# A change to a kernel

A Trainium2 kernel in raw Bass. Each change is traced through the code before it is run; then its result is given, and at the end why.

## The inputs

From the reference program:

~~~python
D_MODEL = 1024
BATCH = 1
SEQ = 2048
DEPTH = 1
CHUNK = 64
N_META = 16
HEAD_DIM = 64
A_HEADS = 8
A_KV_HEADS = 2
A_WINDOW = 128
A_WINDOW_CHUNKS = A_WINDOW // CHUNK
B_HEADS = 8
B_KV_RANK = 128
IDX_HEADS = 8
IDX_DIM = 64
TOPK_MAX = 256
B_Q_BLOCK = 64
D_FF = -(-8 * D_MODEL // (3 * 256)) * 256
DEEPNORM_ALPHA = (2 * DEPTH) ** 0.25
DEEPNORM_BETA = (8 * DEPTH) ** -0.25
A_Q = A_HEADS * HEAD_DIM
A_KV = A_KV_HEADS * HEAD_DIM
B_Q = B_HEADS * HEAD_DIM
IN_COLS = (A_Q, A_KV, A_KV, B_Q, B_KV_RANK, IDX_HEADS * IDX_DIM, IDX_DIM, IDX_HEADS, 2 * D_MODEL)
IN_WIDTH = sum(IN_COLS)
kernel_name = "hybrid_swa_sink_dsa_gated_deepnorm"
_drawn_inputs = setup_inputs
def setup_inputs(seed: int = 0) -> dict:
    key = jax.random.key(seed)
    ks = jax.random.split(key, 24)
    def nrm(k, shape, scale):
        return jax.random.normal(k, shape, jnp.float32) * scale
    beta = DEEPNORM_BETA
    return {
        "x": nrm(ks[0], (BATCH, SEQ, D_MODEL), 1.0),
        "meta_tokens": nrm(ks[1], (N_META, D_MODEL), 1.0),
        "ln0_g": 1.0 + nrm(ks[2], (D_MODEL,), 0.02),
        "ln0_b": nrm(ks[3], (D_MODEL,), 0.02),
        "w_in": nrm(ks[4], (DEPTH, D_MODEL, IN_WIDTH), D_MODEL ** -0.5),
        "b_gate": nrm(ks[5], (DEPTH, 2 * D_MODEL), 0.02),
        "kv_norm_g": 1.0 + nrm(ks[6], (DEPTH, B_KV_RANK), 0.02),
        "w_uk": nrm(ks[7], (DEPTH, B_HEADS, B_KV_RANK, HEAD_DIM), B_KV_RANK ** -0.5),
        "w_uv": nrm(ks[8], (DEPTH, B_HEADS, B_KV_RANK, HEAD_DIM), B_KV_RANK ** -0.5),
        "k_idx_g": 1.0 + nrm(ks[9], (DEPTH, IDX_DIM), 0.02),
        "k_idx_b": nrm(ks[10], (DEPTH, IDX_DIM), 0.02),
        "sinks": nrm(ks[11], (DEPTH, A_HEADS), 0.5),
        "w_o_a": nrm(ks[12], (DEPTH, A_Q, D_MODEL), A_Q ** -0.5 * beta),
        "w_o_b": nrm(ks[13], (DEPTH, B_Q, D_MODEL), B_Q ** -0.5 * beta),
        "w_out": nrm(ks[14], (DEPTH, D_MODEL, D_MODEL), D_MODEL ** -0.5 * beta),
        "ln1_g": 1.0 + nrm(ks[15], (DEPTH, D_MODEL), 0.02),
        "ln1_b": nrm(ks[16], (DEPTH, D_MODEL), 0.02),
        "w_ff_gate": nrm(ks[17], (DEPTH, D_MODEL, D_FF), D_MODEL ** -0.5),
        "w_ff_up": nrm(ks[18], (DEPTH, D_MODEL, D_FF), D_MODEL ** -0.5),
        "w_ff_down": nrm(ks[19], (DEPTH, D_FF, D_MODEL), D_FF ** -0.5 * beta),
        "ln2_g": 1.0 + nrm(ks[20], (DEPTH, D_MODEL), 0.02),
        "ln2_b": nrm(ks[21], (DEPTH, D_MODEL), 0.02),
    }
def setup_inputs(seed=0):
    import zlib
    import numpy as np
    out = dict(_drawn_inputs(seed))
    spreads = {}
    factors = {'meta_tokens': 8.0,
     'b_gate': 8.0,
     'kv_norm_g': 8.0,
     'k_idx_g': 5.134,
     'k_idx_b': 6.364,
     'sinks': 8.0,
     'ln1_g': 2.748,
     'ln1_b': 2.729,
     'ln2_g': 2.953,
     'ln2_b': 2.749}
    for name, (base, spread) in spreads.items():
        noise = np.random.default_rng([zlib.crc32(name.encode()), seed]).standard_normal(out[name].shape)
        drawn = base * np.exp(spread * noise) if base else spread * noise
        out[name] = __import__('jax').numpy.asarray(drawn.astype(out[name].dtype))
    for name, factor in factors.items():
        out[name] = (out[name] * factor).astype(out[name].dtype)
    return out
~~~

## The kernel

This version passes the check below. Parts that the changes do not touch are left out, as marked.

~~~python
from contextlib import ExitStack
import concourse.bass as bass
from concourse import mybir
ALU = mybir.AluOpType
ACT = mybir.ActivationFunctionType
AX = mybir.AxisListType.X
F32 = mybir.dt.float32
F32R = mybir.dt.float32r
I32 = mybir.dt.int32
BF16 = mybir.dt.bfloat16
P = 128
D = 1024
KT = D // P
SEQ = 2048
META = 16
L = SEQ + META
CHUNK = 64
HEADS = 8
DH = 64
# ... lines 20 to 22 left out
GROUP = 512
NG = SEQ // GROUP
TPG = GROUP // P
ALPHA = 2.0 ** 0.25
PAD = CHUNK
LP = L + PAD
BIG = 1e37
MARK = -3e38
R_QA, R_KA, R_VA, R_QB, R_CB, R_QI, R_KI, R_WI, R_GATE = 0, 512, 640, 768, 1280, 1408, 1920, 1984, 2048
SPLIT_CHUNKS = 16
GATE_COL = 1992
FIRST_CHUNKS, KEY_CHUNKS = [4, 5, 10, 15, 11, 12, 13, 14], 4
# ... lines 35 to 37 left out
MANTISSA = 23
EXPONENTS = [64, 32, 16, 8, 4, 2, 1]
ROUNDS = len(EXPONENTS) + 1 + MANTISSA
TILES = SEQ // P
STEPS = TILES * HEADS
WH = WA // 2
PT = 4
IDX_AHEAD = 4 * HEADS
LATE = TILES // 2 - 2
LATE_STEPS = {LATE: 37, LATE + 1: 71}
FIRST_STEP, LAST_STEP = -IDX_AHEAD - 7, max(HEADS * (2 * LATE - 2) + 10, STEPS - IDX_AHEAD + 1)
# ... lines 49 to 56 left out
class Scope(ExitStack):
# ... lines 58 to 64 left out
    def sem(self, name):
        self.all_sems.append(self.enter_context(self.nc.semaphore(f"{self.tag}_{name}")))
        return self.all_sems[-1]
# ... lines 68 to 73 left out
def make_identity(nc, pool, ident, ready):
    pool.memset(ident[:, :], 0.0)
    pool.drain()
    pool.affine_select(out=ident[:, :], in_=ident[:, :], compare_op=ALU.not_equal, fill=1.0, base=0,
                       pattern=[[-1, P]], channel_multiplier=1).then_inc(ready, 1)
def width(t):
    return META + P * (t + 1)
def blocks(t):
    many = -(-width(t) // 1024)
# ... lines 83 to 92 stand in the diff
        index = width(m // HEADS) + 200 if 0 <= m < STEPS else 0
        tally = 2 * width(2 * q + 2) + 3200 if 0 <= q < LATE - 1 else 0
# ... lines 95 to 101 stand in the diff
        m = n + IDX_AHEAD + 4
# ... lines 103 to 118 stand in the diff
def pieces_in(n):
    return [divmod(p, KT) for p in PIECE_STEPS.get(n, [])]
def units_in(n):
    return [u for u, c in pieces_in(n) if c == KT - 1]
def units_behind(n, lag):
    return units_in(n - lag) if n - lag < -IDX_AHEAD else units_in(n - lag - 1) if n - lag > -IDX_AHEAD else []
def project_and_select(nc, x, meta_tokens, ln0_g, ln0_b, w_in, b_gate, kv_norm_g, k_idx_g, k_idx_b, h0, proj, v_nat, h_kept, c_kept, dist_kept, late_score, w_uk, wuk_t):
    c_nat_kept, c_hi_kept, c_lo_kept = c_kept
    with Scope(nc, "pj") as s:
        h_hi, h_lo = [s.sb(f"h_hi{u}", [P, KT, GROUP], F32R) for u in range(2)], [s.sb(f"h_lo{u}", [P, KT, GROUP], F32R) for u in range(2)]
        ident = s.sb("ident", [P, P])
        raw = [s.sb(f"raw{u}", [P, KT, P]) for u in range(2)]
        first_hi, first_lo = s.sb("first_hi", [P, KT, P], F32R), s.sb("first_lo", [P, KT, P], F32R)
        id_ready = s.sem("id_ready")
        first_loaded = s.sems("first_loaded")
        of_units = (s.sems("w_loaded"), s.sem("hi_ready"), s.sem("lo_ready"), s.sem("acc_ready"), s.sem("acc_copied"), s.sems("stored", 3), s.sems("h_loaded"),
                    s.sem("g_loaded"), s.sem("key_loaded"), s.sem("nat_ready"), s.sem("square_ready"), s.sem("var_ready"), s.sem("rstd_ready"),
                    s.sem("norm_ready"), s.sem("back_ready"), s.sem("key_hi"), s.sem("key_lo"), s.sem("v_stored"), s.sems("n_stored"), s.sems("c_stored"))
        of_search = (s.sem("iota_ready"), s.sem("scale_ready"), s.sem("wi_loaded"), s.sem("wi_ready"), s.sem("widx_ready"), s.sem("qi_loaded"), s.sem("qi_hi"), s.sem("qi_lo"),
                     s.sem("idx_ready"), s.sem("rel_ready"), s.sem("rel_free"), s.sem("idx_done"), s.sems("count_ready"), s.sems("sign_ready"),
                     s.sems("cand_ready"), s.sems("kth_ready"), s.sem("fix_ready"), s.sem("fix_counted"), s.sem("dist_ready"), s.sem("dist_stored"))
        def columns(chunk):
            first = chunk * P if chunk < SPLIT_CHUNKS else chunk * P - (R_GATE - GATE_COL)
            return w_in[0].rearrange("(k p) c -> p k c", p=P)[:, :, first:first + P]
        with Scope(nc, "ln") as a:
            xt = [a.sb(f"x{u}", [P, D]) for u in range(2)]
            spare = [late_score[1][:, c // 2, c % 2 * D:c % 2 * D + D] for c in range(4)] + [late_score[0][:, c, 0:D] for c in range(2)]
            raws = [t[:, :, :] for t in raw] + [t.rearrange("p (k c) -> p k c", k=KT) for t in spare]
            hm_hi, hm_lo = a.sb("hm_hi", [P, KT, META], F32R), a.sb("hm_lo", [P, KT, META], F32R)
            held_hi = [a.sb(f"held_hi{c}", [P, KT, P], F32R) for c in range(len(FIRST_CHUNKS))]
            held_lo = [a.sb(f"held_lo{c}", [P, KT, P], F32R) for c in range(len(FIRST_CHUNKS))]
            hb = [a.sb(f"h{v}", [P, D]) for v in range(3)]
            gain, shift = a.sb("gain", [P, D]), a.sb("shift", [P, D])
# ... lines 152 to 155 left out
            half_ln = a.sb("half", [P, 1])
            part = [late_score[0][:, c, D:D + GROUP] for c in range(2)] + [wuk_t[:, :, :].rearrange("p j c -> p (j c)")]
# ... lines 158 to 164 stand in the diff
            turned_ready, hi_ready, lo_ready = a.sem("turned_ready"), a.sem("hi_ready"), a.sem("lo_ready")
            held_hi_ready, held_lo_ready = a.sem("held_hi_ready"), a.sem("held_lo_ready")
            acc_ready, acc_copied = a.sem("acc_ready"), a.sem("acc_copied")
            part_stored, kept_stored = a.sems("part_stored", 3), a.sems("kept_stored")
# ... lines 169 to 183 stand in the diff
                return 0 if g == NG else META + g * GROUP
            with nc.Block() as block:
                @block.sync
                def _(sp):
# ... lines 188 to 191 left out
                        sp.dma_start(xt[i % 2][0:n, :], meta_tokens if r is None else x[0, r:r + P, :]).then_inc(x_loaded[i % 2], 16)
                    def store(i):
# ... lines 194 to 199 stand in the diff
                        sp.wait_ge(acc_copied, k + 1)
                        sp.dma_start(proj[row:row + P, col:col + width_of(g)], part[k % 3][:, 0:width_of(g)]).then_inc(part_stored[k % 3], 16)
                    def keep(g):
                        sp.wait_ge(lo_ready, ready_at(g))
# ... lines 204 to 212 stand in the diff
                        sp.dma_start(v_nat[0:PAD, half_cols * 64:half_cols * 64 + 64], zeros[0:PAD, 0:PAD]).then_inc(zero_stored, 16)
                    done = 0
# ... lines 215 to 231 stand in the diff
                            keep(1)
                    for k in range(done, len(SUMS)):
                        store_sum(k)
                    for g in range(2):
                        sp.wait_ge(kept_stored[g], 32)
                    for v in range(3):
                        sp.wait_ge(h_stored[v], 16 * len(range(v, NT, 3)))
                        sp.wait_ge(part_stored[v], 16 * len(range(v, len(SUMS), 3)))
                @block.gpsimd
                def _(pool):
                    make_identity(nc, pool, ident, id_ready)
                    pool.memset(half_ln[:, :], -0.5)
                    pool.memset(zeros[:, 0:PAD], 0.0).then_inc(zero_ready, 1)
# ... lines 245 to 249 left out
                    def add_shift(i):
                        n = TOKENS[i][1]
                        pool.wait_ge(scaled, i + 1)
                        pool.tensor_tensor(hb[i % 3][0:n, :], hb[i % 3][0:n, :], shift[0:n, :], ALU.add).then_inc(h_ready, 1)
                        pool.drain()
# ... lines 255 to 261 stand in the diff
                            pool.wait_ge(held_hi_ready, c + 1)
                            pool.tensor_tensor(held_lo[c][:, :, :], raws[c], f32(held_hi[c][:, :, :]), ALU.subtract).then_inc(held_lo_ready, 1)
                    add_shift(NT - 1)
                    pool.wait_ge(next_hi_ready, 1)
                    pool.tensor_tensor(first_lo[:, :, :], raw[0][:, :, :], f32(first_hi[:, :, :]), ALU.subtract).then_inc(next_lo_ready, 1)
                @block.vector
                def _(dve):
                    def statistics(i):
# ... lines 270 to 279 left out
                        if i >= 3:
# ... lines 281 to 287 stand in the diff
                        n = TOKENS[i][1]
                        dve.wait_ge(hi_ready, i + 1)
                        dve.tensor_tensor(split_of(h_lo, hm_lo, i), turned[i % 2][:, :, 0:n], f32(split_of(h_hi, hm_hi, i)), ALU.subtract).then_inc(lo_ready, 1)
                    for i in range(NT):
# ... lines 292 to 294 left out
                    low_part(NT - 2)
                    low_part(NT - 1)
                @block.tensor
                def _(pe):
# ... lines 299 to 318 left out
                    done = 0
# ... lines 320 to 327 left out
                def _(act):
                    def hold(c):
                        act.wait_ge(w_loaded[c], 16)
                        act.activation(held_hi[c][:, :, :], raws[c], ACT.Copy).then_inc(held_hi_ready, 1)
                    def scale(i):
                        n, u = TOKENS[i][1], i % 2
                        act.wait_ge(centered, i + 1)
                        act.wait_ge(rstd_ready, i + 1)
                        act.activation(hb[i % 3][0:n, :], hb[i % 3][0:n, :], ACT.Copy, scale=rstd[u][0:n, :]).then_inc(scaled, 1)
                    def high_part(i):
                        n, g = TOKENS[i][1], i // TPG
                        act.wait_ge(turned_ready, i + 1)
                        if g in (2, 3):
                            act.wait_ge(acc_ready, NF * (g - 1))
                            act.wait_ge(kept_stored[g - 2], 32)
                        act.activation(split_of(h_hi, hm_hi, i), turned[i % 2][:, :, 0:n], ACT.Copy).then_inc(hi_ready, 1)
                    def copy_sum(k):
                        n = width_of(SUMS[k][0])
                        act.wait_ge(acc_ready, k + 1)
                        if k >= 3:
                            act.wait_ge(part_stored[k % 3], 16 * (k // 3))
# ... lines 349 to 370 stand in the diff
            row = [a.sb(f"row{v}", [P, GROUP]) for v in range(3)]
            bias_rows = a.sb("bias_rows", [SPLIT_CHUNKS, P])
            ki_hi = a.sb("ki_hi", [P, L], F32R)
            kg, bias, stats, mean_var = a.sb("kg", [P, DH]), a.sb("bias", [P, SPLIT_CHUNKS]), a.sb("stats", [P, 6]), a.sb("mv", [P, 2])
            square, var_eps = a.sb("square", [P, 1]), a.sb("ve", [P, 2])
            ki_lo = a.sb("ki_lo", [P, L], F32R)
            kb, rstd, neg_scale, undo = a.sb("kb", [P, DH]), a.sb("rstd", [P, 2]), a.sb("neg_scale", [P, HEADS // 2]), a.sb("undo", [P, 2])
            count, wanted, sign = a.sb("count", [P, 2]), a.sb("wanted", [P, 2]), a.sb("sign", [P, 2])
            cg = a.sb("cg", [P, P])
            cin, kin, vin = a.sb("cin", [P, P]), a.sb("kin", [DH, P]), a.sb("vin", [P, P])
# ... lines 381 to 384 left out
            w_idx = a.sb("w_idx", [P, TILES, HEADS])
# ... lines 386 to 392 left out
            wi_all = dist[0:HEADS, 0:SEQ]
# ... lines 394 to 397 left out
            above, left = a.sb("above", [P, 2]), a.sb("left", [P, 2])
            powers, steps = a.sb("powers", [P, MANTISSA]), a.sb("steps", [P, 2, MANTISSA])
            eights = a.sb("eights", [P, 3, 8])
            half = a.sb("half", [P, 2])
            acc = [a.ps(f"acc{u}", [P, GROUP]) for u in range(2)]
            nat, back = a.ps("nat", [P, 512]), a.ps("back", [P, 512])
# ... lines 404 to 410 left out
            def cuts(t):
                many = 1 if width(t) < 400 else max(2, len(blocks(t)))
# ... lines 413 to 419 left out
            def search_a(n, half):
                q, at = divmod(n + HEADS, 2 * HEADS)
                return (q + 1, 2 * at - 1 + half) if 0 <= q < LATE - 1 else (None, None)
            def search_b(n, half):
                q, at = divmod(n, 2 * HEADS)
# ... lines 425 to 432 left out
            def measured(n):
                if n < HEADS:
                    return {-15: 0, -10: 1}.get(n)
                return n // HEADS + 1 if n % HEADS == 6 and n // HEADS + 1 < 2 * LATE else None
            def flat(tile):
                return tile[:, :, :].rearrange("p k c -> p (k c)")
# ... lines 439 to 445 stand in the diff
                    sp.dma_start(kg[:, :], k_idx_g.to_broadcast([P, DH])).then_inc(g_loaded, 16)
                    sp.dma_start(kb[:, :], k_idx_b.to_broadcast([P, DH])).then_inc(g_loaded, 16)
                    def load_keys(j):
# ... lines 449 to 451 left out
                        for dst, r, rows in ((cin, R_CB, P), (kin, R_KI, DH), (vin, R_VA, P)):
                            sp.dma_start(dst[0:rows, 0:n], proj[r:r + rows, first + PAD:first + PAD + n]).then_inc(key_loaded, 16)
                    def load_weights(k):
                        sp.wait_ge(lo_ready, k - 1)
                        sp.dma_start(raw[k % 2][:, :, :], columns(LOADS[k])).then_inc(w_loaded[k % 2], 16)
# ... lines 457 to 460 left out
                    def load_qi(t):
                        if t:
                            sp.wait_ge(qi_lo, t)
                        cols = slice(t * P + PAD + META, t * P + PAD + META + P)
# ... lines 465 to 470 stand in the diff
                        sp.wait_ge(acc_copied, u + 1)
                        sp.dma_start(proj[chunk * P:chunk * P + P, col:col + GROUP], row[u % 3][:, :]).then_inc(stored[u % 3], 16)
# ... lines 473 to 477 left out
                    def store_natural(j):
                        first, n = KEY_TILES[j]
                        sp.wait_ge(square_ready, j + 1)
                        sp.dma_start(v_nat[first + PAD:first + PAD + n, :], vn[0:n, :]).then_inc(v_stored, 16)
# ... lines 482 to 490 left out
                    for n in range(FIRST_STEP, LAST_STEP + 1):
                        m = n + IDX_AHEAD
                        for u in units_in(n):
# ... lines 494 to 503 stand in the diff
                                store_keys(u - 3)
                            for r in range(2):
# ... lines 506 to 511 stand in the diff
                                sp.sem_clear(sem)
                        if measured(n - 1) is not None:
                            store_distances(measured(n - 1))
                    store_row(len(UNITS) - 1)
                    for v in range(3):
                        sp.wait_ge(stored[v], 16 * len(range(v, len(UNITS), 3)))
# ... lines 518 to 523 left out
                def _(pool):
                    pool.iota(ints, pattern=[[-1, L]], base=META, channel_multiplier=1).then_inc(iota_ready, 1)
# ... lines 526 to 662 left out
                def _(pe):
                    def turn_keys(j):
                        n = KEY_TILES[j][1]
                        if j == 0:
                            pe.wait_ge(widx_ready, 1)
# ... lines 668 to 672 left out
                        pe.transpose(nat[0:n, 0:P], cin[:, 0:n], ident[:, :])
                        pe.transpose(nat[0:n, 2 * P:2 * P + DH], kin[:, 0:n], ident[0:DH, 0:DH])
                        pe.transpose(nat[0:n, P:2 * P], vin[:, 0:n], ident[:, :]).then_inc(nat_ready, 1)
                    def turn_back(j):
                        n = KEY_TILES[j][1]
                        pe.wait_ge(norm_ready, j + 1)
                        if j:
                            pe.wait_ge(key_lo, j)
                        pe.transpose(back[:, 0:n], cn[j % 2][0:n, :], ident[0:n, 0:n])
                        pe.transpose(back[:, P:P + n], kn[j % 2][0:n, :, :].rearrange("p a d -> p (a d)"), ident[0:n, 0:n]).then_inc(back_ready, 1)
                    def piece(u, c):
                        chunk, g, k = UNITS[u]
# ... lines 685 to 692 left out
                        if c == KT - 1:
                            last.then_inc(acc_ready, 1)
                            if u < NK:
# ... lines 696 to 701 stand in the diff
                        a0, wb = cuts(t)[b]
                        if h == 0 and b == 0:
                            pe.wait_ge(qi_lo, t + 1)
                            pe.wait_ge(key_lo, t + 2)
                        if i >= 2:
                            pe.wait_ge(rel_ready, i - 1)
                        for a in range(0, wb, 512):
                            n = min(512, wb - a)
                            cols = slice(a0 + a, a0 + a + n)
# ... lines 711 to 721 stand in the diff
                        m = n + IDX_AHEAD + 2
                        pieces = pieces_in(n)
                        for b in range(index_blocks(m))[:1]:
                            index(m, b)
# ... lines 726 to 734 left out
                def _(act):
                    def high_part(k):
                        if k == 1:
                            act.wait_ge(first_loaded[1], 16)
                        else:
                            act.wait_ge(w_loaded[k % 2], 16 * (k // 2))
                            act.wait_ge(acc_ready, LAST_OF_LOAD[k - 2] + 1)
                        act.activation(w_hi[k % 2][:, :, :], raw[k % 2][:, :, :], ACT.Copy).then_inc(hi_ready, 1)
                    def evacuate(u):
                        chunk, g, k = UNITS[u]
                        act.wait_ge(acc_ready, u + 1)
                        if u >= 3:
                            act.wait_ge(stored[u % 3], 16 * (u // 3))
                        if chunk < SPLIT_CHUNKS:
                            act.activation(row[u % 3][:, :], acc[u % 2][:, :], ACT.Copy).then_inc(acc_copied, 1)
                        else:
                            at = chunk - SPLIT_CHUNKS
                            act.activation(row[u % 3][:, :], acc[u % 2][:, :], ACT.Sigmoid, bias=bias[:, at:at + 1]).then_inc(acc_copied, 1)
                    def squares(j):
# ... lines 754 to 760 left out
                        act.activation(vn[0:n, :], nat[0:n, P:2 * P], ACT.Copy).then_inc(square_ready, 1)
                    def high_keys(j):
                        first, n = KEY_TILES[j]
                        act.wait_ge(back_ready, j + 1)
                        if j >= 2:
                            act.wait_ge(c_stored[j % 2], 32 * (j // 2))
                        act.activation(ch[j % 2][:, 0:n], back[:, 0:n], ACT.Copy)
                        act.activation(ki_hi[:, first:first + n], back[:, P:P + n], ACT.Copy).then_inc(key_hi, 1)
                    def high_index(t):
                        act.wait_ge(qi_loaded, 32 * (t + 1))
                        act.activation(qi_2[t % 2][:, :, :], qi[:, :, :], ACT.Copy).then_inc(qi_hi, 1)
# ... lines 772 to 789 left out
                    def tally(q, r):
# ... lines 791 to 800 left out
                    def part_b(n, half):
# ... lines 802 to 804 left out
                        elif q:
                            if r == 0:
                                flip(q)
# ... lines 808 to 814 stand in the diff
                    for j in range(HEADS // 2):
                        act.activation(wuk_t[:, j, :], nat[:, j * P:j * P + P], ACT.Copy, scale=neg_scale[:, j:j + 1])
                    act.drain()
                    act.sem_inc(widx_ready, 1)
                    high_index(0)
                    for n in range(FIRST_STEP, LAST_STEP + 1):
# ... lines 821 to 827 left out
                        for u in units_in(n - 1):
                            k = UNITS[u][2]
                            evacuate(u)
                            if u == LAST_OF_LOAD[k] and k + 2 < len(LOADS):
                                high_part(k + 2)
# ... lines 833 to 838 stand in the diff
                        if m >= 0 and m % HEADS == 3 and m // HEADS + 1 < TILES:
                            high_index(m // HEADS + 1)
                    for u in units_in(LAST_STEP):
                        evacuate(u)
                @block.vector
                def _(dve):
# ... lines 845 to 868 left out
                    def low_keys(j):
# ... lines 870 to 872 left out
                        dve.tensor_tensor(ki_lo[:, first:first + n], back[:, P:P + n], f32(ki_hi[:, first:first + n]), ALU.subtract).then_inc(key_lo, 1)
# ... lines 874 to 927 left out
                    def tally(q, r):
# ... lines 929 to 1041 left out
                    dve.wait_ge(widx_ready, 1)
                    dve.wait_ge(g_loaded, 48)
                    for n in range(FIRST_STEP, LAST_STEP + 1):
# ... lines 1045 to 1054 left out
                        t, at = selected(n)
                        if t:
                            select(t, at, 0)
# ... lines 1058 to 1062 left out
                        if index_blocks(m) and m % HEADS == HEADS - 1:
                            hide(m // HEADS)
# ... lines 1065 to 1070 stand in the diff
    return s.all_sems
def attention(nc, proj, v_nat, wuk_t, w_uv, sinks, attn, c_kept, dist_kept, score, done_with):
    c_nat_kept, c_hi_kept, c_lo_kept = c_kept
    with Scope(nc, "at") as s:
        ident = s.sb("ident", [P, P])
        c_nat = s.sb("c_nat", [P, 17 * P])
        wuv = s.sb("wuv", [P, HEADS, DH])
# ... lines 1078 to 1107 left out
        above, left = s.sb("above", [P, 2]), s.sb("left", [P, 2])
        powers, steps = s.sb("powers", [P, MANTISSA]), s.sb("steps", [P, 2, MANTISSA])
# ... lines 1110 to 1113 left out
        id_ready, const_ready, w_loaded, c_loaded = s.sem("id_ready"), s.sem("const_ready"), s.sem("w_loaded"), s.sems("c_loaded")
# ... lines 1115 to 1180 left out
        with nc.Block() as block:
            @block.sync
            def _(sp):
# ... lines 1184 to 1247 left out
            def _(pool):
# ... lines 1249 to 1389 left out
            def _(pe):
# ... lines 1391 to 1414 left out
                def window_logits(t, n):
# ... lines 1416 to 1418 left out
                    for h in range(4 * n, 4 * n + 4):
                        r = slice(h % 2 * DH, h % 2 * DH + DH)
                        at = h % 2 * 512 + h // 2 % 2 * 256
                        last = pe.matmul(big_l[i % 2][:, at:at + WA], qa[r, h // 2, :], k_win[r, n, :], start=True, stop=True)
                    last.then_inc(log_ready, 1)
                def transpose(item):
                    u, k = turn_at[item]
                    kind, n, f = item
                    if kind == "window":
                        pe.wait_ge(exp_a, 4 * n + f + 1)
                    elif f == 0:
                        pe.wait_ge(p_ready, n + 1)
                    if k:
                        pe.wait_ge(turn_free[u], k)
                    if kind == "window":
                        for m in range(4):
                            h, b = 2 * f + m // 2, m % 2
                            last = pe.transpose(turn[u][0:WH, m * P:m * P + P], u_a[:, h, b * WH:b * WH + WH], ident[:, :])
                    else:
                        for m, (a, rows) in enumerate(fours(n // HEADS)[f]):
                            last = pe.transpose(turn[u][0:rows, m * P:m * P + P], u_b[n % 3][:, a:a + rows], ident[:, :])
                    last.then_inc(turn_ready[u], 1)
                def weigh(item):
                    u, k = turn_at[item]
                    v, _ = pt_at[item]
# ... lines 1444 to 1531 left out
            def _(act):
# ... lines 1533 to 1535 left out
                def latent_exp(n):
# ... lines 1537 to 1539 left out
                    act.activation(u_b[n % 3][:, 0:width(t)], u_b[n % 3][:, 0:width(t)], ACT.Exp, bias=min_b[:, c, len(blocks(t)) - 1:len(blocks(t))],
                                   scale=-1.0, accum_out=den_b[:, c:c + 1]).then_inc(p_ready, 1)
# ... lines 1542 to 1549 left out
                def evacuate(item):
# ... lines 1551 to 1554 left out
                    rows, many = four[0][1], len(four)
# ... lines 1556 to 1586 left out
                def tally(q, r):
# ... lines 1588 to 1640 left out
            def _(dve):
# ... lines 1642 to 1751 left out
                def tally(q, r):
# ... lines 1753 to 1815 left out
def mix_and_ffn(nc, proj, attn, h0, h1_turned_d, h1_nat, comb, f_kept, down_comb, w_o_a, w_o_b, w_out, ln1_g, ln1_b, w_gate, w_up, w_down,
                ln2_g, ln2_b, out, outer):
    with Scope(nc, "ff") as s:
        ident = s.sb("ident", [P, P])
# ... lines 1820 to 1824 left out
        bank = s.ps("bank", [P, 8, GROUP])
# ... lines 1826 to 1836 left out
        raw_all = s.sb("raw", [P, 3 * KT * 2 * P])
        stats, mean_var = s.sb("stats", [P, TPG, 2, 6]), s.sb("mv", [P, TPG, 2])
        half_stats = s.sb("half_stats", [P, TPG, 2, 6])
        var_eps, rstd, half = s.sb("ve", [P, TPG]), s.sb("rstd", [P, TPG]), s.sb("half", [P, 1])
# ... lines 1841 to 1851 left out
        raw = [raw_all[:, 4 * D + u * D:4 * D + u * D + D] for u in range(2)]
# ... lines 1853 to 1862 left out
        w_loaded, hi_ready, lo_ready, w_used = s.sems("w_loaded"), s.sems("hi_ready"), s.sems("lo_ready"), s.sems("w_used")
# ... lines 1864 to 1909 left out
        after = NI * (NQ - 1)
        NORMS = {after + k: (0, 0, a) for a, k in enumerate((1, 4, 8, 12))} | {after + k: (0, 1, a) for a, k in enumerate((16, 20, 24, 28))}
# ... lines 1912 to 1949 left out
        with nc.Block() as block:
            @block.sync
            def _(sp):
# ... lines 1953 to 2031 left out
                def store_sum(it, j):
                    sp.wait_ge(fsum_ready, 4 * it + j + 1)
                    p, k = divmod(it, NI)
                    sp.dma_start(f_kept[p, DOWN.index(FSUMS[j])][:, k, :], fsums[:, j, :]).then_inc(fsum_stored[j], 16)
# ... lines 2036 to 2155 left out
            def _(pool):
# ... lines 2157 to 2225 left out
                for d in range(D_STEPS):
# ... lines 2227 to 2229 left out
                    if d - 1 in NORMS:
                        at, h, a = NORMS[d - 1]
# ... lines 2232 to 2243 left out
            def _(act):
# ... lines 2245 to 2378 left out
                def scale(p, h, a):
                    act.wait_ge(centered2, norm_index(p, h, a) + 1)
                    act.wait_ge(rstd_ready, TPG * (NG + 2 * p + h) + a + 1)
                    act.activation(resid[h][:, a, :], resid[h][:, a, :], ACT.Copy, scale=rstd[:, a:a + 1]).then_inc(scaled2, 1)
# ... lines 2383 to 2476 left out
            def _(dve):
# ... lines 2478 to 2562 left out
                def corner(it, which, m):
                    q, at = {"11": (1, 0), "22": (3, 0), "12": (6, 1)}[which]
# ... lines 2565 to 2717 left out
            def _(pe):
# ... lines 2719 to 2830 left out
def build(nc, x, meta_tokens, ln0_g, ln0_b, w_in, b_gate, kv_norm_g, w_uk, w_uv, k_idx_g, k_idx_b, sinks, w_o_a, w_o_b,
          w_out, ln1_g, ln1_b, w_ff_gate, w_ff_up, w_ff_down, ln2_g, ln2_b, out, phases=4):
    h0 = nc.dram_tensor("h0", (L, D), F32, kind="Internal").ap()
    proj = nc.dram_tensor("proj", (4096, LP), F32, kind="Internal").ap()
# ... lines 2835 to 2837 left out
    c_kept = (nc.dram_tensor("c_nat_kept", (L, P), F32, kind="Internal").ap(), nc.dram_tensor("c_hi_kept", (P, L), F32, kind="Internal").ap(),
              nc.dram_tensor("c_lo_kept", (P, L), F32, kind="Internal").ap())
    dist_kept = nc.dram_tensor("dist_kept", (TILES, P, L), F32, kind="Internal").ap()
    with Scope(nc, "out") as outer:
        outer.sems("stored", TPG + 1)
# ... lines 2843 to 2873 left out
~~~

## The check

Each version is built for the chip and then run in the instruction-level simulator with its race detector on. The run must end, and the outputs must be finite and agree with the reference within bounds. A version can fail by a data race, a semaphore race, a deadlock, NaN or inf, wrong values, a read of memory that it has not written, or a refusal by the build. The simulator fills memory that was never written with NaN and refuses most reads of bytes that still belong to an earlier tile. The race detector takes semaphore waits and drains, with what follows from them, as order. Queue order serves between TensorE's matmuls and transposes, except in the row-tile case below; on another engine it does not order a compute instruction's write after an earlier compute instruction's read, whatever the distance. It also counts as data races, when nothing orders them, two engines on one PSUM bank and 32-partition quadrant, reads included; two matmuls from different row tiles of one tiling mode into one bank and quadrant; and two Pool instructions in which different Q7 cores both read or both write the same 16 partitions, the cores being counted from each operand's start partition. A wait on an engine's compute instruction covers its earlier compute instructions. Most reads of SBUF or PSUM bytes last written under another tensor's name are refused, padding included.

## Change 1, to the kernel above

~~~diff
--- before.py
+++ after.py
@@ -83,10 +83,13 @@
     size = -(-width(t) // many // META) * META
     return [(a, min(size, width(t) - a)) for a in range(0, width(t), size)]
 def unit_order():
-    many = len(OTHERS)
-    units = [(c, g, k) for k, c in enumerate(OTHERS[:many - 2]) for g in (2, 3)]
-    units += [(OTHERS[k], g, k) for g in (2, 3) for k in (many - 2, many - 1)]
-    return units + [(c, g, len(OTHERS) + k) for k, c in enumerate(OTHERS) for g in (0, 1)], 2 * OTHERS
+    many, left = len(OTHERS), len(LEFT)
+    units = [(c, 3, k) for k, c in enumerate(LEFT[:KEY_CHUNKS])]
+    units += [(c, g, KEY_CHUNKS + k) for k, c in enumerate(LEFT[KEY_CHUNKS:]) for g in (2, 3)]
+    units += [(c, g, left + k) for k, c in enumerate(OTHERS[:many - 2]) for g in (2, 3)]
+    units += [(OTHERS[k], g, left + k) for g in (2, 3) for k in (many - 2, many - 1)]
+    half = len(units)
+    return units + [(c, g, left + many + k) for k, c in enumerate(OTHERS) for g in (0, 1)], LEFT + 2 * OTHERS, half
 def piece_steps():
     def columns(n):
         m, (t, h), q = n + IDX_AHEAD, divmod(n, HEADS), (n + HEADS) // (2 * HEADS)
@@ -95,7 +98,7 @@
         chosen = [1, 2, 1, 2, 1, 1, 1, 0][h] * width(t + 1) if 0 < t < 2 * LATE - 1 else 0
         return 500 + 1.2 * index + tally + chosen
     steps, lead, passed, total = {}, KT * (-FIRST_STEP - IDX_AHEAD), 0, sum(columns(n) for n in range(-IDX_AHEAD, LAST_STEP + 1))
-    done, many_in_all, held_at = 0, KT * len(UNITS), LAST_STEP
+    done, many_in_all, first_half, held_at = 0, KT * len(UNITS), KT * FIRST_HALF, LAST_STEP
     for n in range(FIRST_STEP, LAST_STEP + 1):
         passed += columns(n) if n >= -IDX_AHEAD else 0
         due = KT * (n - FIRST_STEP + 1) if n < -IDX_AHEAD else lead + (many_in_all - lead) * passed / total + KT * (n > LAST_STEP - HEADS)
@@ -103,16 +106,18 @@
         if m >= 0 and m % HEADS == 0 and m < STEPS:
             due = max(due, KT * (m // HEADS + 4))
         many = max(0, min(int(due + 0.01), many_in_all) - done)
-        if done < many_in_all // 2:
-            many = min(many, many_in_all // 2 - done)
-            held_at = n if done + many == many_in_all // 2 else held_at
+        if done < first_half:
+            many = min(many, first_half - done)
+            held_at = n if done + many == first_half else held_at
         elif n <= held_at + RELOAD_STEPS:
             many = 0
-        steps[n] = range(done, done + min(many, KT if done < many_in_all // 2 or n > LAST_STEP - HEADS else KT - 1))
+        steps[n] = range(done, done + min(many, KT if done < first_half or n > LAST_STEP - HEADS else KT - 1))
         done = steps[n].stop
     return steps
 OTHERS = [0, 1, 2, 3, 6, 7, 8, 9] + list(range(SPLIT_CHUNKS, 2 * SPLIT_CHUNKS))
-UNITS, LOADS = unit_order()
+LEFT = [10, 5, 15, 4, 11, 12, 13, 14]
+UNITS, LOADS, FIRST_HALF = unit_order()
+LEFT_UNITS, LATE_WI, EARLY = KEY_CHUNKS + 2 * (len(LEFT) - KEY_CHUNKS), 5, 3 * GROUP
 LAST_OF_LOAD = {k: max(u for u, x in enumerate(UNITS) if x[2] == k) for k in range(len(LOADS))}
 LAST_OF_GROUP = {g: max(u for u, x in enumerate(UNITS) if x[1] == g) for g in range(NG)}
 PIECE_STEPS = piece_steps()
@@ -158,7 +163,8 @@
             zeros = part[0]
             turned = [a.ps(f"turned{u}", [P, KT, P]) for u in range(2)]
             acc = [a.ps(f"acc{v}", [P, GROUP]) for v in range(4)]
-            gb_loaded, zero_ready, zero_stored = a.sem("gb_loaded"), a.sem("zero_ready"), a.sem("zero_stored")
+            gain_loaded, shift_loaded = a.sem("gain_loaded"), a.sem("shift_loaded")
+            zero_ready, zero_stored = a.sem("zero_ready"), a.sem("zero_stored")
             x_loaded, w_loaded = a.sems("x_loaded"), a.sems("w_loaded", len(FIRST_CHUNKS))
             var_ready, rstd_ready, centered, scaled, h_ready = a.sem("var_ready"), a.sem("rstd_ready"), a.sem("centered"), a.sem("scaled"), a.sem("h_ready")
             h_stored = a.sems("h_stored", 3)
@@ -169,15 +175,22 @@
             next_hi_ready, next_lo_ready = of_units[1], of_units[2]
             TOKENS = [(META + P * i, P, P * i) for i in range(TILES)] + [(0, META, None)]
             NT, NF = len(TOKENS), len(FIRST_CHUNKS)
-            SUMS = [(g, c) for g in range(NG) for c in range(NF)] + [(NG, c) for c in range(KEY_CHUNKS)]
+            SUMS = [(g, c) for g in range(2) for c in range(NF)] + [(2, c) for c in range(KEY_CHUNKS)] + [(NG, c) for c in range(KEY_CHUNKS)]
+            BEHIND = {3: [0], 4: [1], 5: [2], 6: [3], 7: [4], 8: [5], 9: [6, 7, 8], 10: [9], 11: [10], 12: [11],
+                      13: [12, 13, 14, 15, 16], 14: [17], 15: [18], 16: [19, 20, 21, 22, 23]}
+            HELD = {4: [0], 5: [1], 6: [2], 7: [3], 8: [4], 9: [5], 10: [6, 7]}
+            COPIED_AHEAD = {12: [11, 12, 13]}
+            COPIED_BEHIND = BEHIND | {12: [], 13: [14, 15, 16]}
             def ready_at(g):
                 return min(TPG * (g + 1), NT)
             def split_of(tiles, meta, i):
                 return tiles[i // TPG % 2][:, :, i % TPG * P:i % TPG * P + P] if i < TILES else meta[:, :, :]
             def sums_behind(i):
-                return [2 * (i - TPG), 2 * (i - TPG) + 1] if TPG <= i < TILES else []
+                return BEHIND.get(i, [])
             def held_in(i):
-                return [2 * (i - 3), 2 * (i - 3) + 1] if 3 <= i < 3 + NF // 2 else []
+                return HELD.get(i, [])
+            def held_ahead(i):
+                return [c for n in ((9, 10) if i == 2 * TPG else (i + 1,)) for c in held_in(n)] if i <= 2 * TPG else []
             def width_of(g):
                 return META if g == NG else GROUP
             def first_column(g):
@@ -194,6 +207,8 @@
                         col, n, r = TOKENS[i]
                         sp.wait_ge(h_ready, i + 1)
                         sp.dma_start(h0[col:col + n, :], hb[i % 3][0:n, :]).then_inc(h_stored[i % 3], 16)
+                    def load_held(c):
+                        sp.dma_start(raws[c], columns(FIRST_CHUNKS[c])).then_inc(w_loaded[c], 16)
                     def store_sum(k):
                         g, c = SUMS[k]
                         row, col = FIRST_CHUNKS[c] * P, PAD + first_column(g)
@@ -204,9 +219,10 @@
                         sp.dma_start(h_kept[g, 0], f32(h_hi[g][:, :, :]).rearrange("p k c -> p (k c)")).then_inc(kept_stored[g], 16)
                         sp.dma_start(h_kept[g, 1], f32(h_lo[g][:, :, :]).rearrange("p k c -> p (k c)")).then_inc(kept_stored[g], 16)
                     load(0)
-                    sp.dma_start(gain[:, :], ln0_g.rearrange("(a d) -> a d", a=1).to_broadcast([P, D])).then_inc(gb_loaded, 16)
+                    sp.dma_start(gain[:, :], ln0_g.rearrange("(a d) -> a d", a=1).to_broadcast([P, D])).then_inc(gain_loaded, 16)
                     load(1)
-                    sp.dma_start(shift[:, :], ln0_b.rearrange("(a d) -> a d", a=1).to_broadcast([P, D])).then_inc(gb_loaded, 16)
+                    sp.dma_start(shift[:, :], ln0_b.rearrange("(a d) -> a d", a=1).to_broadcast([P, D])).then_inc(shift_loaded, 16)
+                    load_held(0)
                     sp.wait_ge(zero_ready, 1)
                     sp.dma_start(proj[R_KA:R_KA + P, 0:PAD], zeros[:, 0:PAD]).then_inc(zero_stored, 16)
                     for half_cols in range(2):
@@ -215,17 +231,16 @@
                     for i in range(NT):
                         if i + 2 < NT:
                             load(i + 2)
-                        for c in held_in(i + 2):
-                            sp.dma_start(raws[c], columns(FIRST_CHUNKS[c])).then_inc(w_loaded[c], 16)
-                        if i == 7:
+                        if 0 < i < NF:
+                            load_held(i)
+                        if i == 8:
                             for u in range(2):
                                 sp.wait_ge(held_lo_ready, u + 1)
                                 sp.dma_start(raw[u][:, :, :], columns(LOADS[u])).then_inc(first_loaded[u], 16)
                         store(i)
-                        if i >= 2:
-                            for _ in sums_behind(i - 2):
-                                store_sum(done)
-                                done += 1
+                        for _ in COPIED_AHEAD.get(i - 1, []) + COPIED_BEHIND.get(i - 1, []):
+                            store_sum(done)
+                            done += 1
                         if i == 6:
                             keep(0)
                         if i == 10:
@@ -255,7 +270,7 @@
                     for i in range(NT):
                         inverse_root(i)
                         if i == 1:
-                            pool.wait_ge(gb_loaded, 32)
+                            pool.wait_ge(shift_loaded, 16)
                         if i:
                             add_shift(i - 1)
                         for c in held_in(i):
@@ -281,7 +296,7 @@
                             dve.wait_ge(turned_ready, i - 2)
                             dve.wait_ge(h_stored[v], 16 * (i // 3))
                         if i == 0:
-                            dve.wait_ge(gb_loaded, 32)
+                            dve.wait_ge(gain_loaded, 16)
                         dve.scalar_tensor_tensor(out=hb[v][0:n, :], in0=xt[u][0:n, :], scalar=mean_var[u][0:n, 0:1], in1=gain[0:n, :],
                                                  op0=ALU.subtract, op1=ALU.mult).then_inc(centered, 1)
                     def low_part(i):
@@ -349,22 +364,20 @@
                         else:
                             act.wait_ge(zero_stored, 48)
                         act.activation(part[k % 3][:, 0:n], acc[k % 4][:, 0:n], ACT.Copy).then_inc(acc_copied, 1)
-                    done = 0
+                    scale(0)
                     for i in range(NT):
-                        scale(i)
-                        for c in held_in(i):
+                        if i + 1 < NT:
+                            scale(i + 1)
+                        for c in held_ahead(i):
                             hold(c)
-                        if i:
-                            high_part(i - 1)
-                        if i >= 2:
-                            for _ in sums_behind(i - 2):
-                                copy_sum(done)
-                                done += 1
-                    high_part(NT - 1)
-                    act.wait_ge(first_loaded[0], 16)
-                    act.activation(first_hi[:, :, :], raw[0][:, :, :], ACT.Copy).then_inc(next_hi_ready, 1)
-                    for k in range(done, len(SUMS)):
-                        copy_sum(k)
+                        for k in COPIED_AHEAD.get(i, []):
+                            copy_sum(k)
+                        high_part(i)
+                        if i + 1 == NT:
+                            act.wait_ge(first_loaded[0], 16)
+                            act.activation(first_hi[:, :, :], raw[0][:, :, :], ACT.Copy).then_inc(next_hi_ready, 1)
+                        for k in COPIED_BEHIND.get(i, []):
+                            copy_sum(k)
             done_with = a.all_sems
         with Scope(nc, "se") as a:
             w_hi, w_lo = [first_hi, a.sb("w_hi", [P, KT, P], F32R)], [first_lo, a.sb("w_lo", [P, KT, P], F32R)]
@@ -439,7 +452,7 @@
             with nc.Block() as block:
                 @block.sync
                 def _(sp):
-                    sp.dma_start(wi_all, proj[R_WI:R_WI + HEADS, PAD + META:LP]).then_inc(wi_loaded, 16)
+                    sp.dma_start(wi_all[:, 0:EARLY], proj[R_WI:R_WI + HEADS, PAD + META:PAD + META + EARLY]).then_inc(wi_loaded, 16)
                     sp.dma_start(wuk.rearrange("r (h d) -> r h d", h=HEADS), w_uk[0].rearrange("h r d -> r h d")).then_inc(wi_loaded, 16)
                     sp.dma_start(bias_rows[:, :], b_gate[0].rearrange("(c p) -> c p", p=P)).then_inc(wi_loaded, 16)
                     sp.dma_start(cg[:, :], kv_norm_g.to_broadcast([P, P])).then_inc(g_loaded, 16)
@@ -465,6 +478,12 @@
                         for half in range(2):
                             sp.dma_start(qi[half * DH:half * DH + DH, :, :],
                                          proj[R_QI:R_QI + 512, cols].rearrange("(h d) c -> d h c", d=DH)).then_inc(qi_loaded, 16)
+                    def left_stored():
+                        for v in range(3):
+                            sp.wait_ge(stored[v], 16 * len(range(v, LEFT_UNITS, 3)))
+                    def load_late_wi():
+                        sp.wait_ge(stored[UNITS.index((15, 3, 2)) % 3], 16)
+                        sp.dma_start(wi_all[:, EARLY:SEQ], proj[R_WI:R_WI + HEADS, PAD + META + EARLY:LP]).then_inc(wi_loaded, 16)
                     def store_row(u):
                         chunk, g, k = UNITS[u]
                         col = PAD + META + g * GROUP
@@ -494,10 +513,15 @@
                             chunk, g, k = UNITS[u]
                             if u == LAST_OF_LOAD[k] and k + 3 < len(LOADS):
                                 load_weights(k + 3)
+                            if u + 1 == 12:
+                                for v in range(3):
+                                    sp.wait_ge(stored[v], 16)
                             if u + 1 < NK:
                                 load_keys(u + 1)
                             if u:
                                 store_row(u - 1)
+                            if u == LATE_WI - 1:
+                                load_late_wi()
                             if u < NK:
                                 store_natural(u)
                             if 3 <= u < NK + 3:
@@ -506,6 +530,8 @@
                                 if u == LAST_OF_GROUP[r + 2]:
                                     load_group(r)
                         if m >= 0 and m % HEADS == 5 and m // HEADS + 2 < TILES:
+                            if m // HEADS + 2 == 2 * TPG:
+                                left_stored()
                             load_qi(m // HEADS + 2)
                         if n == STEPS // 2:
                             for sem in done_with:
@@ -696,6 +722,8 @@
                                 turn_keys(u)
                             if 1 < u <= NK + 1:
                                 turn_back(u - 2)
+                            if u == LATE_WI:
+                                turn_late_wi()
                     def index(m, b):
                         t, h = divmod(m, HEADS)
                         i = idx_at[m, b]
@@ -711,11 +739,17 @@
                             pe.matmul(big_i[i % 2][:, a:a + n], qi_2[t % 2][:, h, :], ki_hi[:, cols], start=True, stop=False)
                             last = pe.matmul(big_i[i % 2][:, a:a + n], qi_2[t % 2][:, h, :], ki_lo[:, cols], start=False, stop=True)
                         last.then_inc(idx_ready, 1)
+                    def turn_late_wi():
+                        pe.wait_ge(wi_loaded, 64)
+                        for t in range(EARLY // P, TILES):
+                            at = 2 * P + (t - EARLY // P) * HEADS
+                            last = pe.transpose(back[:, at:at + HEADS], wi_all[:, t * P:t * P + P], ident[0:HEADS, 0:HEADS])
+                        last.then_inc(wi_ready, 1)
                     def turn_constants():
                         pe.wait_ge(wi_loaded, 48)
                         for j in range(HEADS // 2):
                             pe.transpose(nat[:, j * P:j * P + P], wuk[:, j * P:j * P + P], ident[:, :])
-                        for t in range(TILES):
+                        for t in range(EARLY // P):
                             pe.transpose(back[:, t * HEADS:t * HEADS + HEADS], wi_all[:, t * P:t * P + P], ident[0:HEADS, 0:HEADS])
                         pe.transpose(back[:, P:P + SPLIT_CHUNKS], bias_rows[:, :], ident[0:SPLIT_CHUNKS, 0:SPLIT_CHUNKS]).then_inc(wi_ready, 1)
                     for n in range(FIRST_STEP, LAST_STEP + 1):
@@ -808,7 +842,7 @@
                             tally(q, r)
                     high_part(1)
                     act.wait_ge(wi_ready, 1)
-                    act.activation(w_idx[:, :, :], back[:, 0:TILES * HEADS].rearrange("p (t h) -> p t h", h=HEADS), ACT.Copy,
+                    act.activation(w_idx[:, 0:EARLY // P, :], back[:, 0:EARLY // P * HEADS].rearrange("p (t h) -> p t h", h=HEADS), ACT.Copy,
                                    scale=HEADS ** -0.5 * DH ** -0.5)
                     act.activation(bias[:, :], back[:, P:P + SPLIT_CHUNKS], ACT.Copy)
                     act.wait_ge(scale_ready, 1)
@@ -833,6 +867,11 @@
                         for u in units_in(n - 1):
                             if 1 < u <= NK + 1:
                                 high_keys(u - 2)
+                        if LATE_WI in units_in(n - 1):
+                            act.wait_ge(wi_ready, 2)
+                            many = TILES - EARLY // P
+                            act.activation(w_idx[:, EARLY // P:TILES, :], back[:, 2 * P:2 * P + many * HEADS].rearrange("p (t h) -> p t h", h=HEADS), ACT.Copy,
+                                           scale=HEADS ** -0.5 * DH ** -0.5).then_inc(widx_ready, 1)
                         for u in units_behind(n, 0):
                             if u < NK:
                                 squares(u)
@@ -1065,6 +1104,7 @@
                         if t:
                             select(t, at, 1)
                         if n == -15:
+                            dve.wait_ge(widx_ready, 2)
                             first_pair()
                         if measured(n) is not None and n < 0:
                             distances(measured(n))
~~~

### Trace

1. Hunks in order.
- `unit_order`: adds `LEFT` units and returns `half`.
- `piece_steps`: `first_half` replaces `many_in_all // 2`.
- Constants: `LEFT`, `FIRST_HALF`, `LEFT_UNITS`, `LATE_WI`, `EARLY`.
- ln semaphores: `gb_loaded` becomes `gain_loaded` and `shift_loaded`.
- `SUMS`, `BEHIND`, `HELD`, `COPIED_*`: fewer sums, new positions for them.
- sync (ln): `load_held` one chunk per step; store order from the tables.
- gpsimd and vector (ln): one wait each on the split semaphores.
- scalar (ln): `scale` one token ahead; holds and copies by table.
- sync (se): `wi_all` loaded in two parts; `left_stored`, `load_late_wi`, a wait at key tile 12.
- tensor (se): `turn_late_wi` writes PSUM `back`; `turn_constants` shortened.
- scalar (se): `w_idx` written in two parts, with a second `widx_ready`.
- vector (se): `widx_ready` 2 before `first_pair`.

2. Units. `LEFT` gives u0 to u3 = (10,3,0), (5,3,1), (15,3,2), (4,3,3); u4 to u11 are chunks 11 to 14 with groups 2 and 3. So `LEFT_UNITS` = 4 + 2*4 = 12, and `half` = 12 + 48 = 60. `SUMS` keeps 16 + 4 + 4 = 24: all first chunks for groups 0 and 1, the four key chunks for group 2, and the META columns. What it drops is group 3 of chunks 4, 5, 10, 15 and groups 2 and 3 of chunks 11 to 14, exactly the twelve `LEFT` units. No cell of `proj` is lost.

3. Does the ln block deadlock? First trip: ScalarE at i=3 runs `scale(4)`, `hold(0)`, `high_part(3)`, then `copy_sum(0)`. Pool reaches `held_lo[0]` at i=4 after `inverse_root(4)` and `add_shift(3)`; both precede anything ScalarE blocks on. `scale(4)` gets `rstd_ready` 5 from that same `inverse_root(4)`. Closed.

4. Middle trip: `high_part(8)` has g=2 and waits `acc_ready` 8, sum 7, listed behind i=9. TensorE's token 9 needs `h_ready` 10, hence `scaled` 10; ScalarE issued `scale(9)` at i=8 before that wait. Sums 6 and 7 need `held_lo` 8; `held_ahead(8)` is `held_in(9) + held_in(10)` = [5, 6, 7], issued before `high_part(8)`. Banks: sum 7 uses `acc[3]`, last held by sum 3, copied at i=6. It proceeds if TensorE calls `sums_behind(i)` at step i; those lines (299 to 327) are left out, so that is not decided here.

5. Later trip: `high_part(12)` waits `acc_ready` 16. `COPIED_AHEAD[12]` copies 11, 12 and 13 first, freeing `acc[3]`, `acc[0]` and `acc[1]`. Copy 13 needs the store of sum 10, issued by sync at i=12. Sync at i=13 then stores 11, 12, 13, all copied before the wait. Last: i=16 copies 19 to 23; sync's tail loop stores 19 to 23, and `part` 1 for copy 22 waits only for sum 19. Closed under the same condition.

6. Weight reuse of `raw`: sync at i=8 waits `held_lo_ready` 1 and 2 before loading `LOADS[0]` and `LOADS[1]`. Pool's subtraction follows ScalarE's hold through `held_hi_ready`, so both readers are covered. `gain` is read by VectorE after `gain_loaded` 16, and `shift` by Pool after `shift_loaded` 16; each semaphore has one DMA.

7. Key tile 12 can reach group 3 columns. `if u + 1 == 12` waits `stored[v]` 16 for v = 0, 1, 2, which are units 0, 1, 2 (chunks 10, 5, 15). Could unit 3's increments fill `stored[0]`? `evacuate(3)` waits `stored[0]` 16 before writing the row, and `store_row(3)` waits `acc_copied` 4, so no mixing.

8. `left_stored` runs at m=53, n=21, needing 4 stores per semaphore. Seven units finish before n=-32, and the floor `KT * (m // HEADS + 4)` alone gives 10 by then. With tallies weighing 3200 and more per step from n=-8, roughly 30 units are due by n=21, so `store_row(11)` has been issued. No hang.

9. `wi_loaded`: three early DMAs make 48, and the late one makes 64. Could the late one satisfy the wait for 48? It follows `stored[2]` 16, which follows evacuations, which follow ScalarE's `wait_ge(wi_ready, 1)`, hence `turn_constants`. Ordered. The write to `wi_all` sits in `dist`; VectorE's added `widx_ready` 2 at n=-15 precedes `first_pair` and `distances(0)`. Other uses of `dist` before that are in left-out lines.

10. `turn_late_wi` runs inside `piece(5, 7)` and writes `back[:, 256:288]`. `back` is `[P, 512]` fp32, 2 KiB per partition, so it is one bank, and 128-partition transposes touch all quadrants. Who else is in that bank at unit 5? Immediately before it TensorE runs `turn_back(3)`, ending in `.then_inc(back_ready, 1)`, so `back_ready` = 4. Then it waits only `wi_ready`'s source, `wi_loaded` 64, and issues four more transposes into `back`.

11. ScalarE in the same round runs `high_keys(3)`: `act.wait_ge(back_ready, j + 1)`, i.e. 4, then `c_stored[1]` 32, then reads `back[:, 0:n]` and `back[:, P:P + n]`. Is there any wait there on the late transposes? `act.wait_ge(wi_ready, 2)` stands after the `high_keys` loop. `evacuate(5)` waits `acc_ready` 6, signalled before `turn_back(3)`. In the other direction, `turn_late_wi` waits neither `key_hi` nor `key_lo` for tile 3; `turn_back(3)` required only `key_lo` 3, tiles 0 to 2. So TensorE writes and ScalarE reads the same bank and quadrants with no order between them. Disjoint columns do not help: the Trainium skill's PSUM page says a different address in the same bank and quadrant still collides.

12. A second pair: after `high_keys(3)` increments `key_hi`, ScalarE reads `back[:, 256:288]` into `w_idx`, while VectorE's `low_keys(3)` reads `back[:, P:P + n]`. ScalarE does not wait `key_lo` 4 before that read. The same page counts ScalarE reads against VectorE reads as collisions too. The waits of `low_keys` are left out, but the first pair rests wholly on printed lines.

13. Remaining places: `turn_back(4)` at unit 6 waits `key_lo` 4, which protects tile 3's data but does nothing for the pairs above. `w_idx` columns 12 to 15 are written long before tile 12 is indexed, and VectorE's n=-15 wait covers its reads.

14. Weighing: the ln tables hold together on the printed lines, and the proj hand-offs carry completion waits. The late `wi` transposes share the `back` bank with an open read of key tile 3, unordered on every schedule, and this arises early in the second block, before any output could differ. Forecast: a data race reported as a PSUM bank conflict on `back`, TensorE against ScalarE or ScalarE against VectorE.

Verdict before the run: it fails with a data race (chance of passing: 8 in 100).

### Result

The version failed with a data race.

~~~text
PsumBankConflict: PSUM bank conflict (core 0): Activation READ(se_back) and the earlier PE WRITE(se_back) both use PSUM bank 3, partitions 0-31, and nothing orders them: the earlier instruction is PE instruction #905 and engine Activation is only synchronized with PE instructions through #901.
Prior Instruction I-3677 :  PE Matmult out=[dt.float32@se_back_set+280:[[512, 128], [1, 8]]] in=[dt.float32@pj_ident_set:[[128, 8], [1, 8]], dt.float32@se_dist_set+1920:[[2064, 8], [1, 128]]] start_tensor_calc=True stop_tensor_calc=True is_transpose=True tile_size=(32, 128) tile_position=(0, 0)  update:S[pj_wi_ready]++1
Current Instruction I-7537 : ACT Activation wait:S[pj_c_stored1]>=32 out=[dt.float32r@se_ch1_set:[[128, 128], [1, 128]]] in=[dt.float32@se_back_set:[[512, 128], [1, 128]], 0, 1, 0] func=ActivationFunctionType.Copy 
~~~

## Trying a fix

Step 11 found this pair. PE #905, writing column 280, is the last transpose of `turn_late_wi`, `t` = 15; I-7537, waiting `pj_c_stored1` 32, is `high_keys(3)`, ordered only through #901, `turn_back(3)`. Step 12's second pair is mended too: the late read moves before `key_hi`.

~~~diff
--- before.py
+++ after.py
@@ -721,8 +721,8 @@
                             if u < NK:
                                 turn_keys(u)
+                            if u == LATE_WI:
+                                turn_late_wi()
                             if 1 < u <= NK + 1:
                                 turn_back(u - 2)
-                            if u == LATE_WI:
-                                turn_late_wi()
                     def index(m, b):
                         t, h = divmod(m, HEADS)
@@ -742,4 +742,5 @@
                     def turn_late_wi():
                         pe.wait_ge(wi_loaded, 64)
+                        pe.wait_ge(key_lo, LATE_WI - 2)
                         for t in range(EARLY // P, TILES):
                             at = 2 * P + (t - EARLY // P) * HEADS
@@ -797,4 +798,9 @@
                         first, n = KEY_TILES[j]
                         act.wait_ge(back_ready, j + 1)
+                        if j == LATE_WI - 2:
+                            act.wait_ge(wi_ready, 2)
+                            many = TILES - EARLY // P
+                            act.activation(w_idx[:, EARLY // P:TILES, :], back[:, 2 * P:2 * P + many * HEADS].rearrange("p (t h) -> p t h", h=HEADS), ACT.Copy,
+                                           scale=HEADS ** -0.5 * DH ** -0.5).then_inc(widx_ready, 1)
                         if j >= 2:
                             act.wait_ge(c_stored[j % 2], 32 * (j // 2))
@@ -868,9 +874,4 @@
                             if 1 < u <= NK + 1:
                                 high_keys(u - 2)
-                        if LATE_WI in units_in(n - 1):
-                            act.wait_ge(wi_ready, 2)
-                            many = TILES - EARLY // P
-                            act.activation(w_idx[:, EARLY // P:TILES, :], back[:, 2 * P:2 * P + many * HEADS].rearrange("p (t h) -> p t h", h=HEADS), ACT.Copy,
-                                           scale=HEADS ** -0.5 * DH ** -0.5).then_inc(widx_ready, 1)
                         for u in units_behind(n, 0):
                             if u < NK:
~~~

`key_lo` 3 now precedes the late transposes, `back_ready` 4 covers them, and `key_hi` 4 covers the late read. `turn_back(4)` waits `key_lo` 4, likely reached through a `key_hi` wait in left-out `low_keys`. The late load depends on unit 2's store, not on `turn_back(3)`, so no cycle appears. Counts and space are unchanged. The main risk is a later fault that this conflict hid, such as an unprinted use of `dist`. Chance of passing: 77 in 100.

The patched version deadlocked.

~~~text
DeadlockException: Deadlock detected!
simulate(): machine quiescent with 5 timeline(s) still parked — deadlock:
  Core 0: SP is stuck at I-2179 (DMACopy, kernel.py:491): pj_acc_copied (Sem113) is 103 and must be >= 108. Everything found on this core that adds to it has run; ACT I-9642 (Activation, kernel.py:787) is the last in program order.
  Core 0: DVE is stuck at I-11873 (EventSemaphore, just before kernel.py:1703): barrier_Pool_Activation_PE_DVE_SP_release (Sem97) is 0 and must be >= 1. PL I-11878 (EventSemaphore, just before kernel.py:75) would add 4, but comes 1 instruction after I-11877, where PL is stuck; 2 more instructions would add to it.
[cut]
~~~

### A second try, on top of the first

The bank conflict is gone; a second fault now shows. SP needs `acc_copied` 108, ScalarE's additions end at 103; the message is cut after DVE. `LEFT` raises `len(UNITS)` from 96 to 108, yet `piece_steps` places only 103. Were units 103 to 106 scheduled, `store_row(103)` would stop first at 104; instead the final `store_row(107)` stops. The first half is 480 pieces, reached near n = 47 at 8 per step. The remaining 384 get 8 per step only for n = 90 to 97, 64 pieces, and `KT - 1` before. A count of 103 means resuming at n = 49 or 50: 351 or 344 placed. `RELOAD_STEPS` is left out. Lifting the cap supplies 392 or 384 without touching the hold or any wait.

~~~diff
--- before.py
+++ after.py
@@ -112,5 +112,5 @@
         elif n <= held_at + RELOAD_STEPS:
             many = 0
-        steps[n] = range(done, done + min(many, KT if done < first_half or n > LAST_STEP - HEADS else KT - 1))
+        steps[n] = range(done, done + min(many, KT))
         done = steps[n].stop
     return steps
~~~

From n = 50 the 48 steps to 97 place exactly 384 pieces, and `due` stays ahead of that line; resuming at 49 leaves one step over. At most one unit still ends per step, as in the first half, and `units_in(LAST_STEP)` evacuates a unit ending at 97. The margin is thin but the schedule is fixed at build. Remaining risk lies in left-out lines and in later blocks, whose values have not yet been checked. Chance of passing: 80 in 100.

The patched version passed the check.

The pass bears out both causes: the patch orders both `back` pairs and places all 108 units. It was not run on a chip. It cures, giving up the `KT - 1` cap after the first half, and the last two versions run differ in that line alone. The wait for `wi_ready` 2 is now redundant beside `back_ready` 4. The role of `low_keys` rested on left-out lines. `piece_steps` still returns without checking that `done` reached `many_in_all`.

## Why change 1 failed

The rule is the check's, and the Trainium skill's PSUM page has the same one: two engines on one bank and 32-partition quadrant must be ordered. Before the change, every printed key-tile write to `back` preceded `back_ready`.

The second rule: a wait for a total hangs unless the schedule makes that many increments.

For the conflict, a chip is exposed too: the hardware does not arbitrate, raises `PSUM_COLLISION`, and colliding reads mostly return wrong data.

The trace in hindsight. Steps 10 and 11 decided the first fault and name the reported pair, bank and missing wait.

Step 8 is false in "alone gives 10 by then": `piece_steps` uses `m = n + IDX_AHEAD + 4`, so at n = 20 m is 56 and the floor is 56 // 8 + 4 = 11 units. Its conclusion still stands.

The trace missed the second fault. Step 2 counts the added units, and step 8 follows the schedule only to n = 21; no step asks whether all units are placed by `LAST_STEP`.

Steps 4 and 5 rested on TensorE lines left out; the first run got past that block, and the patched version, with the same tables, passed. Step 12's ScalarE against VectorE pair rested on left-out waits of `low_keys` and was not run to a report; the first try moved that read before `key_hi`. The doubt in step 9 about other uses of `dist` is settled for the patched version by its pass.

To carry over. When extra transposes are put into a PSUM bank that another hand-off already uses, check that they are ordered either before the increment its reader waits on or after that read; a separate semaphore awaited after that read does not order them, and disjoint columns do not help. When units are added to a paced schedule, also count that its steps place them all, because a final wait for the total hangs otherwise.
